# Transformer trunk: sparse and dilated attention, gated convolution, gated embedding, normalisation

A Trainium2 kernel in Tile, and a series of changes to it. Each change is traced through the code, then its result is given.

The kernel scales 512 tokens of width 1024 by the norm weights, splits activations and weights into high and low F32R parts, and forms the large projections from three matmuls per 128-row step in `mm3`. Most weights arrive on the sync queue through the three "raw" slots and are split, most of them into the eight "w" slots; PSUM results pass mainly through the pools `psl`, `pss`, `pst` and `pso`. `nsa_unit` runs compressed, selected and window attention per query block and group, and the loop over `j` runs three dilated attentions; the values and softmax statistics of the last two are reordered through `dv_dram` and `stat_dram`. Gated convolution, the output projection, the gated embedding and the final norm follow, the last stages using the `late` pool. The framework derives the semaphores from recorded tile accesses and hands out slots by tag.

## The inputs

The reference program's inputs, by name, type and shape:

~~~text
x: float32 [1, 512, 1024]
p: float32 [1, 1, 512, 256]
norm_mix: float32 [1, 1024]
w_in: float32 [1, 1024, 4114]
conv_w: float32 [1, 3, 256]
conv_b: float32 [1, 256]
cmp_pe: float32 [1, 2, 32, 64]
cmp_w1: float32 [1, 2, 2048, 64]
cmp_w2: float32 [1, 2, 64, 64]
w_out: float32 [1, 1024, 1024]
w_ple_gate: float32 [1, 1024, 1024]
w_ple_proj: float32 [1, 256, 1024]
norm_final: float32 [1024]
~~~

## The kernel

This version passes the check below.

~~~python
from contextlib import ExitStack
import concourse.bass as bass
import concourse.tile as tile
from concourse import mybir
from concourse.masks import make_identity
F32 = mybir.dt.float32
F32R = mybir.dt.float32r
AF = mybir.ActivationFunctionType
ALU = mybir.AluOpType
AX = mybir.AxisListType
PSUM = bass.MemoryType.PSUM
P = 128
T = 512
NT = T // P
D = 1024
KT = D // P
E = 64
G = 2
R = 3
NCMP = 31
PLE = 256
NEG = -1e30
EPS = 1e-6
QS = 0.125
FM = ["kc", "vc", "q0", "q1", "q2", "ks", "kw", "nz0", "nz1", "nz2",
      "dq0", "dk0", "dq1", "dk1", "dq2", "dk2",
      "ac0", "ah0", "ab0", "az0", "ac1", "ah1", "ab1", "az1",
      "dz0", "dz1", "dz2"]
NA = 2 * G * E + 18 + E
NB = 5 * E
NRING = 8
NPB = 5
def trunk(tc, ins, out):
    nc = tc.nc
    f32 = lambda ap: ap.bitcast(F32)
    with ExitStack() as ctx:
        const = ctx.enter_context(tc.tile_pool(name="const", bufs=1))
        xpool = ctx.enter_context(tc.tile_pool(name="xpool", bufs=1))
        ring = ctx.enter_context(tc.tile_pool(name="ring", bufs=1))
        keep = ctx.enter_context(tc.tile_pool(name="keep", bufs=1))
        gm = const.tile([P, KT], F32, name="gm")
        nc.scalar.dma_start(gm, ins["gm"])
        fm_raw = {}
        def load_fm(name):
            i = FM.index(name)
            raw = ring.tile([P, 1024], F32, name=f"raw_{name}", tag="raw", bufs=3)
            fm_raw[name] = raw
            nc.sync.dma_start(raw, ins["w_fm"][i])
        xraw = []
        for kt in range(KT):
            t = keep.tile([P, T], F32, name=f"xraw{kt}", tag="nk", bufs=14)
            nc.sync.dma_start(t, ins["xT"][kt])
            xraw.append(t)
            if kt == 0:
                load_fm("kc")
            if kt == 1:
                load_fm("vc")
        ident = const.tile([P, P], F32, name="ident")
        make_identity(nc, ident)
        ones = const.tile([P, P], F32, name="ones")
        nc.vector.memset(ones, 1.0)
        mhalf = const.tile([P, 1], F32, name="mhalf")
        nc.vector.memset(mhalf, -0.5)
        convw = const.tile([P, 2, 4], F32, name="convw")
        nc.scalar.dma_start(convw, ins["convw"])
        xh, xl = [], []
        sq = None
        with tc.tile_pool(name="sqp", bufs=1) as sqp:
            ssum = sqp.tile([P, T], F32, name="ssum")
            for kt in range(KT):
                h = xpool.tile([P, T], F32R, name=f"xh{kt}", tag=f"xh{kt}")
                nc.scalar.activation(h, xraw[kt], AF.Copy, scale=gm[:, kt:kt + 1])
                l = xpool.tile([P, T], F32R, name=f"xl{kt}", tag=f"xl{kt}")
                nc.vector.scalar_tensor_tensor(l, xraw[kt], gm[:, kt:kt + 1], f32(h),
                                               op0=ALU.mult, op1=ALU.subtract)
                xh.append(h)
                xl.append(l)
                if kt == 0:
                    nc.scalar.activation(ssum, xraw[kt], AF.Square)
                else:
                    sq = sqp.tile([P, T], F32, name=f"sq{kt}", tag="sq", bufs=2)
                    nc.gpsimd.tensor_tensor(out=sq, in0=xraw[kt], in1=xraw[kt], op=ALU.mult)
                    nc.gpsimd.tensor_tensor(out=ssum, in0=ssum, in1=sq, op=ALU.add)
            rstd = const.tile([P, T], F32, name="rstd")
            rcol = const.tile([P, NT], F32, name="rcol")
            with tc.tile_pool(name="psr", bufs=1, space=PSUM) as psr:
                pr = psr.tile([P, T], F32, name="pr")
                nc.tensor.matmul(pr, ones, ssum, start=True, stop=True)
                nc.vector.tensor_scalar(rstd, pr, 1.0 / D, EPS, op0=ALU.mult, op1=ALU.add)
                nc.gpsimd.tensor_tensor(out=rstd, in0=rstd, in1=mhalf.to_broadcast([P, T]), op=ALU.pow)
                pc = psr.tile([P, NT, P], F32, name="pc")
                for tt in range(NT):
                    nc.tensor.transpose(pc[:, tt, :], rstd[:, tt * P:(tt + 1) * P], ident)
                nc.vector.tensor_copy(rcol, pc[:, :, 0])
        mc = const.tile([P, T], F32, name="mc")
        nc.gpsimd.memset(mc, 0.0)
        nc.gpsimd.affine_select(out=mc, in_=mc, pattern=[[-1, T]], base=T - P, channel_multiplier=1,
                                compare_op=ALU.is_ge, fill=NEG)
        md0 = const.tile([P, 2 * P], F32, name="md0")
        nc.gpsimd.memset(md0, 0.0)
        nc.gpsimd.affine_select(out=md0, in_=md0, pattern=[[-1, 2 * P]], base=P, channel_multiplier=1,
                                compare_op=ALU.is_ge, fill=NEG)
        nc.gpsimd.affine_select(out=md0, in_=md0, pattern=[[1, 2 * P]], base=0, channel_multiplier=-1,
                                compare_op=ALU.is_ge, fill=NEG)
        md2 = const.tile([P, 4, 32], F32, name="md2")
        nc.gpsimd.memset(md2, 0.0)
        nc.gpsimd.affine_select(out=md2, in_=md2, pattern=[[-32, 4], [-1, 32]], base=0, channel_multiplier=1,
                                compare_op=ALU.is_ge, fill=NEG)
        nc.gpsimd.affine_select(out=md2, in_=md2, pattern=[[-32, 4], [0, 32]], base=0, channel_multiplier=1,
                                compare_op=ALU.is_ge, fill=NEG)
        nc.gpsimd.affine_select(out=md2, in_=md2, pattern=[[32, 4], [0, 32]], base=31, channel_multiplier=-1,
                                compare_op=ALU.is_ge, fill=NEG)
        mcmp = const.tile([P, NT, 32], F32, name="mcmp")
        nc.gpsimd.memset(mcmp, 0.0)
        nc.gpsimd.affine_select(out=mcmp, in_=mcmp, pattern=[[P, NT], [-16, 32]], base=-31, channel_multiplier=1,
                                compare_op=ALU.is_ge, fill=NEG)
        nsplit = [0]
        def split(hi, lo, src, eng=None):
            nc.scalar.copy(hi, src)
            if eng is None:
                nsplit[0] += 1
                eng = nc.gpsimd if nsplit[0] % 3 == 0 else nc.vector
            eng.tensor_tensor(out=lo, in0=src, in1=f32(hi), op=ALU.subtract)
        def ring_split(raw, n, nm):
            h = ring.tile([P, 1024], F32R, name=f"{nm}_h", tag="w", bufs=NRING)
            l = ring.tile([P, 1024], F32R, name=f"{nm}_l", tag="w", bufs=NRING)
            split(h[:, :n], l[:, :n], raw[:, :n])
            return h, l
        def mm3(ps, ah, al, bh, bl, first, last):
            nc.tensor.matmul(ps, ah, bh, start=first, stop=False)
            nc.tensor.matmul(ps, ah, bl, start=False, stop=False)
            nc.tensor.matmul(ps, al, bh, start=False, stop=last)
        vst = [keep.tile([P, NT, G, P], F32R, name=f"v{b}", tag="v", bufs=2) for b in range(2)]
        dvn = keep.tile([P, NT, 2, P], F32R, name="dvn")
        gts = const.tile([P, NT, G, R, 3], F32, name="gts")
        yh = [keep.tile([P, T], F32R, name=f"yh{k}", tag="ya", bufs=10) for k in range(5)]
        yl = [keep.tile([P, T], F32R, name=f"yl{k}", tag="ya", bufs=10) for k in range(5)]
        with ExitStack() as actx:
            att = actx.enter_context(tc.tile_pool(name="att", bufs=1))
            psl = actx.enter_context(tc.tile_pool(name="psl", bufs=2, space=PSUM))
            pss = actx.enter_context(tc.tile_pool(name="pss", bufs=3, space=PSUM))
            pst = actx.enter_context(tc.tile_pool(name="pst", bufs=2, space=PSUM))
            pso = actx.enter_context(tc.tile_pool(name="pso", bufs=1, space=PSUM))
            def tmp(nm):
                return att.tile([P, T + 4], F32, name=nm, tag="tmp", bufs=4)[:, :T]
            def lin_fm(name):
                if name not in fm_raw:
                    load_fm(name)
                h, l = ring_split(fm_raw[name], 1024, name)
                ps = psl.tile([P, T], F32, name=f"ps_{name}", tag="lin")
                for kt in range(KT):
                    c = slice(kt * P, (kt + 1) * P)
                    mm3(ps, h[:, c], l[:, c], xh[kt], xl[kt], kt == 0, kt == KT - 1)
                return ps
            def lin_tm(nm, width, evac):
                hs, ls = [], []
                for c in range(3):
                    k0 = 3 * c
                    k1 = min(KT, k0 + 3)
                    raw = ring.tile([P, 1024], F32, name=f"raw_{nm}{c}", tag="raw", bufs=3)
                    n = (k1 - k0) * width
                    nc.sync.dma_start(raw[:, :n], ins[nm][:, k0 * width:k1 * width])
                    h, l = ring_split(raw, n, f"{nm}{c}")
                    hs.append(h)
                    ls.append(l)
                for tt in range(NT):
                    ps = psl.tile([P, T], F32, name=f"ps_{nm}{tt}", tag="lin")
                    s = slice(tt * P, (tt + 1) * P)
                    for kt in range(KT):
                        h, l = hs[kt // 3], ls[kt // 3]
                        c = slice(kt % 3 * width, (kt % 3 + 1) * width)
                        mm3(ps[:, :width], xh[kt][:, s], xl[kt][:, s], h[:, c], l[:, c], kt == 0, kt == KT - 1)
                    evac(tt, ps)
            def evac_hl(dst, ps, tt):
                rc = rcol[:, tt:tt + 1]
                nc.scalar.activation(dst[:, :, 0:E], ps, AF.Copy, scale=rc)
                nc.vector.scalar_tensor_tensor(dst[:, :, E:P], ps, rc, f32(dst[:, :, 0:E]),
                                               op0=ALU.mult, op1=ALU.subtract)
            def evac_q(ps, nm, tag, bufs, pool, perm=None):
                t = tmp(f"t_{nm}")
                nc.vector.tensor_tensor(out=view(t, perm, False), in0=view(ps, perm, True),
                                        in1=view(rstd, perm, True), op=ALU.mult)
                res = []
                for s in range(2):
                    q = pool.tile([P, T], F32R, name=f"{nm}_{s}", tag=tag, bufs=bufs)
                    a, b = slice(s * E, (s + 1) * E), slice((1 - s) * E, (2 - s) * E)
                    nc.scalar.copy(q[a], t[a])
                    nc.vector.tensor_tensor(out=q[b], in0=t[a], in1=f32(q[a]), op=ALU.subtract)
                    res.append(q)
                return res
            def view(ap, perm, nat):
                if perm is None:
                    return ap
                if nat:
                    return ap.rearrange("p (i r) -> p r i", r=perm)
                return ap.rearrange("p (r i) -> p r i", r=perm)
            def evac_k(ps, nm, hi, lo, perm=None):
                t = tmp(f"t_{nm}")
                nc.vector.tensor_tensor(out=view(t, perm, False), in0=view(ps, perm, True),
                                        in1=view(rstd, perm, True), op=ALU.mult)
                for s in range(2):
                    a, b = slice(s * E, (s + 1) * E), slice((1 - s) * E, (2 - s) * E)
                    nc.scalar.copy(hi[s][a], t[a])
                    nc.scalar.dma_start(f32(hi[s][b]), f32(hi[s][a]))
                    nc.vector.tensor_tensor(out=lo[s][a], in0=t[a], in1=f32(hi[s][a]), op=ALU.subtract)
                    nc.scalar.dma_start(f32(lo[s][b]), f32(lo[s][a]))
            cmpA = []
            for i, nm in enumerate(("kc", "vc")):
                ps = lin_fm(nm)
                a32 = att.tile([P, 8, 66], F32, name=f"a32_{nm}", tag="d", bufs=10)
                nc.scalar.dma_start(a32[:, :, 64:66], ins["pe"][i])
                for g in range(G):
                    sp = slice(g * E, (g + 1) * E)
                    src = ps[sp].rearrange("p (m j t) -> p j m t", j=2, t=8)
                    rsv = rstd[sp].rearrange("p (m j t) -> p j m t", j=2, t=8)
                    for j in range(2):
                        nc.vector.tensor_tensor(
                            out=a32[j * E:(j + 1) * E, :, g * 32:(g + 1) * 32].rearrange("p t m -> p m t"),
                            in0=src[:, j], in1=rsv[:, j], op=ALU.mult)
                ah = att.tile([P, 8, 66], F32R, name=f"ah_{nm}", tag="d", bufs=10)
                al = att.tile([P, 8, 66], F32R, name=f"al_{nm}", tag="d", bufs=10)
                split(ah, al, a32, nc.vector)
                cmpA.append((ah, al))
            qst = [[None] * R for _ in range(G)]
            kch = [const.tile([P, G, 32], F32R, name=f"kc{c}") for c in range(2)]
            vcm = const.tile([32, G, P], F32R, name="vcm")
            def compress():
                w2 = const.tile([E, 3 * E], F32, name="w2")
                nc.sync.dma_start(w2, ins["w2"])
                for i in range(2):
                    ah, al = cmpA[i]
                    w1h = [att.tile([P, 4, P], F32R, name=f"w1h{i}{c}", tag="d", bufs=10) for c in range(2)]
                    w1l = [att.tile([P, 4, P], F32R, name=f"w1l{i}{c}", tag="d", bufs=10) for c in range(2)]
                    raw = ring.tile([P, 1024], F32, name=f"raw_w1{i}", tag="raw", bufs=3)
                    nc.sync.dma_start(raw, ins["w1"][i])
                    for c in range(2):
                        split(w1h[c], w1l[c], raw[:, c * 512:(c + 1) * 512].rearrange("p (a b) -> p a b", a=4))
                    pc = psl.tile([P, T], F32, name=f"pcmp{i}", tag="lin")
                    for t in range(8):
                        mm3(pc[:, :66], w1h[t // 4][:, t % 4], w1l[t // 4][:, t % 4], ah[:, t], al[:, t],
                            t == 0, t == 7)
                    up = const.tile([E, 66], F32, name=f"cup{i}")
                    nc.scalar.copy(up, pc[E:P, :66])
                    bc = const.tile([E, 1], F32, name=f"cbias{i}")
                    nc.vector.tensor_tensor(out=bc, in0=pc[0:E, 64:65], in1=up[:, 65:66], op=ALU.add)
                    z = const.tile([E, G, 32], F32, name=f"cz{i}")
                    lo3 = pc[0:E, 0:64].rearrange("p (g m) -> p g m", g=G)
                    up3 = up[:, 0:64].rearrange("p (g m) -> p g m", g=G)
                    nc.vector.memset(z, 0.0)
                    nc.vector.scalar_tensor_tensor(z[:, :, 0:NCMP], lo3[:, :, 0:NCMP], bc[:, 0:1], up3[:, :, 1:32],
                                                   op0=ALU.add, op1=ALU.add)
                    th = const.tile([E, G, 32], F32, name=f"cth{i}")
                    nc.scalar.activation(th, z, AF.Tanh, scale=0.5)
                    h1 = const.tile([E, G, 32], F32, name=f"ch1{i}")
                    nc.vector.scalar_tensor_tensor(h1, th, 1.0, z, op0=ALU.add, op1=ALU.mult)
                    p2 = psl.tile([P, T], F32, name=f"pcm2{i}", tag="lin")
                    if i == 0:
                        o = p2[:, 0:64]
                        nc.tensor.matmul(o, w2[:, 0:P], h1.rearrange("p g n -> p (g n)"), start=True, stop=True)
                        o3 = o.rearrange("p (g n) -> p g n", g=G)
                        nc.scalar.mul(kch[0], o3, 0.5)
                        nc.vector.scalar_tensor_tensor(kch[1], o3, 0.5, f32(kch[0]), op0=ALU.mult, op1=ALU.subtract)
                    else:
                        for g in range(G):
                            nc.tensor.matmul(p2[0:32, g * E:(g + 1) * E], h1[:, g, :], w2[:, P:P + E],
                                             start=True, stop=True)
                        o3 = p2[0:32, 0:P].rearrange("p (g n) -> p g n", g=G)
                        nc.scalar.mul(vcm[:, :, 0:E], o3, 0.5)
                        nc.vector.scalar_tensor_tensor(vcm[:, :, E:P], o3, 0.5, f32(vcm[:, :, 0:E]),
                                                       op0=ALU.mult, op1=ALU.subtract)
            for r in range(R):
                a, b = evac_q(lin_fm(f"q{r}"), f"q{r}", "nk", 14, keep)
                qst[0][r], qst[1][r] = a, b
                if r == 0:
                    compress()
            kb = []
            for nm in ("ks", "kw"):
                ps = lin_fm(nm)
                hi = [keep.tile([P, T], F32R, name=f"{nm}h{g}", tag="nk", bufs=14) for g in range(G)]
                lo = [keep.tile([P, T], F32R, name=f"{nm}l{g}", tag="nk", bufs=14) for g in range(G)]
                evac_k(ps, nm, hi, lo)
                kb.append((hi, lo))
            dv_dram = tc.dram_tile([T, 4, P], F32, name="dv_dram")
            def evac_a(tt, ps):
                v4 = ps[:, 0:2 * G * E].rearrange("p (b g d) -> p b g d", b=2, g=G)
                for b in range(2):
                    evac_hl(vst[b][:, tt], v4[:, b], tt)
                o = 2 * G * E
                th = const.tile([P, 18], F32, name=f"gth{tt}")
                gv = const.tile([P, 18], F32, name=f"gv{tt}")
                nc.vector.tensor_scalar(gv, ps[:, o:o + 18], rcol[:, tt:tt + 1], 0.5, op0=ALU.mult, op1=ALU.mult)
                nc.scalar.activation(th, gv, AF.Tanh)
                nc.vector.tensor_scalar(gts[:, tt].rearrange("p g r b -> p (g r b)"), th, 0.25, 0.25,
                                        op0=ALU.mult, op1=ALU.add)
                evac_hl(dvn[:, tt, 0:1], ps[:, o + 18:o + 18 + E].rearrange("p (h d) -> p h d", h=1), tt)
            lin_tm("w_a", NA, evac_a)
            zb = []
            def silu2(ps, nm):
                t = tmp(f"tz_{nm}")
                nc.vector.tensor_tensor(out=t, in0=ps, in1=rstd, op=ALU.mult)
                th = tmp(f"th_{nm}")
                nc.scalar.activation(th, t, AF.Tanh, scale=0.5)
                z = att.tile([P, T], F32, name=f"z_{nm}", tag="z", bufs=3)
                nc.vector.scalar_tensor_tensor(z, th, 1.0, t, op0=ALU.add, op1=ALU.mult)
                return z
            def nsa_unit(qb, g, ysum):
                nk = (qb + 1) * P
                qs = slice(qb * P, (qb + 1) * P)
                st = att.tile([P, 4, 3, R], F32, name=f"st{qb}{g}", tag="st", bufs=3)
                m, nm_, den, sc = (st[:, i] for i in range(4))
                pcm = pss.tile([P, T], F32, name=f"pc{qb}{g}", tag="s")
                c3 = pcm[:, 0:96].rearrange("p (r n) -> p r n", r=R)
                for r in range(R):
                    for c in range(2):
                        nc.tensor.matmul(c3[:, r], qst[g][r][:, qs], kch[c][:, g], start=c == 0, stop=c == 1)
                s_c = att.tile([P, R, 32], F32, name=f"sc{qb}{g}", tag="sc", bufs=3)
                nc.vector.tensor_tensor(out=s_c, in0=c3, in1=mcmp[:, qb:qb + 1, :].to_broadcast([P, R, 32]), op=ALU.add)
                nc.vector.tensor_reduce(out=m[:, 0], in_=s_c, axis=AX.X, op=ALU.max)
                nc.vector.tensor_scalar_max(m[:, 0], m[:, 0], -1e29)
                nc.vector.tensor_tensor(out=s_c, in0=s_c, in1=m[:, 0].unsqueeze(2).to_broadcast([P, R, 32]),
                                        op=ALU.subtract)
                nc.scalar.activation(s_c, s_c, AF.Exp, scale=QS)
                nc.vector.tensor_reduce(out=den[:, 0], in_=s_c, axis=AX.X, op=ALU.add)
                nc.vector.tensor_scalar_max(den[:, 0], den[:, 0], 1e-30)
                nc.vector.reciprocal(sc[:, 0], den[:, 0])
                nc.vector.tensor_tensor(out=sc[:, 0], in0=sc[:, 0], in1=gts[:, qb, g, :, 0], op=ALU.mult)
                nc.vector.tensor_tensor(out=s_c, in0=s_c, in1=sc[:, 0].unsqueeze(2).to_broadcast([P, R, 32]),
                                        op=ALU.mult)
                ss = {}
                def branch(b):
                    for r in range(R):
                        p_ = pss.tile([P, T], F32, name=f"s{qb}{g}{r}{b}", tag="s")
                        for c in range(2):
                            nc.tensor.matmul(p_[:, :nk], qst[g][r][:, qs], kb[b][c][g][:, :nk],
                                             start=c == 0, stop=c == 1)
                        s_ = att.tile([P, T], F32, name=f"p{qb}{g}{r}{b}", tag="p", bufs=NPB)
                        nc.vector.tensor_tensor_reduce(out=s_[:, :nk], in0=p_[:, :nk], in1=mc[:, T - nk:], scale=1.0,
                                                       scalar=NEG, op0=ALU.add, op1=ALU.max,
                                                       accum_out=m[:, 1 + b, r:r + 1])
                        nc.vector.tensor_scalar_mul(nm_[:, 1 + b, r:r + 1], m[:, 1 + b, r:r + 1], -QS)
                        nc.scalar.activation(s_[:, :nk], s_[:, :nk], AF.Exp, scale=QS, bias=nm_[:, 1 + b, r:r + 1],
                                             accum_out=den[:, 1 + b, r:r + 1])
                        ss[r, b] = s_
                    nc.vector.reciprocal(sc[:, 1 + b], den[:, 1 + b])
                    nc.vector.tensor_tensor(out=sc[:, 1 + b], in0=sc[:, 1 + b], in1=gts[:, qb, g, :, 1 + b],
                                            op=ALU.mult)
                    for r in range(R):
                        nc.vector.tensor_scalar_mul(ss[r, b][:, :nk], ss[r, b][:, :nk], sc[:, 1 + b, r:r + 1])
                po = pso.tile([P, R * P], F32, name=f"o{qb}{g}", tag="o")
                blocks = [(None, 0)] + [(b, k) for b in range(2) for k in range(qb + 1)]
                for i, (b, k) in enumerate(blocks):
                    if k == 0 and b is not None:
                        branch(b)
                    n = 32 if b is None else P
                    pt = pst.tile([P, R, P], F32, name=f"pt{qb}{g}{i}", tag="t")
                    for r in range(R):
                        src = s_c[:, r] if b is None else ss[r, b][:, k * P:(k + 1) * P]
                        nc.tensor.transpose(pt[:n, r], src, ident)
                    th = att.tile([P, R, P], F32R, name=f"pth{qb}{g}{i}", tag="pt", bufs=4)
                    tl = att.tile([P, R, P], F32R, name=f"ptl{qb}{g}{i}", tag="pt", bufs=4)
                    nc.scalar.copy(th[:n], pt[:n])
                    nc.vector.tensor_tensor(out=tl[:n], in0=pt[:n], in1=f32(th[:n]), op=ALU.subtract)
                    v = vcm[:, g] if b is None else vst[b][:, k, g]
                    last = i == len(blocks) - 1
                    nc.tensor.matmul(po, v, th[:n].rearrange("p r q -> p (r q)"), start=i == 0, stop=False)
                    nc.tensor.matmul(po, v, tl[:n].rearrange("p r q -> p (r q)"), start=False, stop=last)
                ot = tmp(f"ot{qb}{g}")
                nc.scalar.copy(ot[0:E, 0:R * P], po[E:P])
                sp = slice(g * E, (g + 1) * E)
                nc.vector.tensor_tensor(out=ysum[sp], in0=po[0:E], in1=ot[0:E, 0:R * P], op=ALU.add)
            for r in range(R):
                zb.append(silu2(lin_fm(f"nz{r}"), f"nz{r}"))
            for qb in range(NT):
                ysum = att.tile([P, R * P], F32, name=f"ysum{qb}", tag="ysum", bufs=2)
                for g in range(G):
                    nsa_unit(qb, g, ysum)
                qs = slice(qb * P, (qb + 1) * P)
                for r in range(R):
                    y = ysum[:, r * P:(r + 1) * P]
                    nc.vector.tensor_tensor(out=y, in0=y, in1=zb[r][:, qs], op=ALU.mult)
                    split(yh[2 + r][:, qs], yl[2 + r][:, qs], y, nc.vector)
            def evac_b(tt, ps):
                v = ps[:, 0:NB].rearrange("p (h d) -> p h d", h=5)
                evac_hl(dvn[:, tt, 1:2], v[:, 0:1], tt)
                dvs = att.tile([P, 4, P], F32R, name=f"dvs{tt}", tag="tmp", bufs=4)
                evac_hl(dvs, v[:, 1:5], tt)
                nc.scalar.dma_start(dv_dram[tt * P:(tt + 1) * P], f32(dvs))
            lin_tm("w_b", NB, evac_b)
            dvp = [keep.tile([P, NT, 2, P], F32R, name=f"dvp{j}", tag="v", bufs=2) for j in range(2)]
            nc.scalar.dma_start(f32(dvp[0]), dv_dram[:, 0:2].rearrange("(i r) h d -> i r h d", r=4))
            v2 = dv_dram[:, 2:4].rearrange("(i b r) h d -> r i b h d", b=4, r=4)
            for rb in range(4):
                nc.scalar.dma_start(f32(dvp[1][rb * 32:(rb + 1) * 32]), v2[rb])
            stat_dram = tc.dram_tile([2, T, 4], F32, name="stat_dram")
            nst = const.tile([P, 3, NT, 4], F32, name="nst")
            ds = [None] * 3
            ysumd = [None] * 3
            PERM = (None, 4, 16)
            for j in range(3):
                dq = evac_q(lin_fm(f"dq{j}"), f"dq{j}", "d", 10, att, PERM[j])
                hi = [att.tile([P, T], F32R, name=f"dkh{j}{s}", tag="d", bufs=10) for s in range(2)]
                lo = [att.tile([P, T], F32R, name=f"dkl{j}{s}", tag="d", bufs=10) for s in range(2)]
                evac_k(lin_fm(f"dk{j}"), f"dk{j}", hi, lo, PERM[j])
                stt = nst[:, 0] if j == 0 else const.tile([P, NT, 4], F32, name=f"dst{j}")
                nmx = const.tile([P, 2, NT], F32, name=f"dnm{j}")
                ys = keep.tile([P, T], F32, name=f"ysd{j}", tag="nk", bufs=14)
                for s in range(2):
                    pb = []
                    for blk in range(NT):
                        lo_k = 0 if j or blk == 0 else (blk - 1) * P
                        if j:
                            lo_k = blk * P
                        hi_k = (blk + 1) * P
                        n = hi_k - lo_k
                        if j == 0 or blk == 0:
                            if j or blk % 2 == 0:
                                p_ = pss.tile([P, T], F32, name=f"ds{j}{s}{blk}", tag="s")
                                off = 0
                                s_ = att.tile([P, T], F32, name=f"dp{j}{s}{blk}", tag="p", bufs=NPB)
                        qs = slice(blk * P, (blk + 1) * P)
                        o_ = slice(off, off + n)
                        off += n
                        for c in range(2):
                            nc.tensor.matmul(p_[:, o_], dq[s][:, qs], (hi, lo)[c][s][:, lo_k:hi_k],
                                             start=c == 0, stop=c == 1)
                        if j == 2:
                            mk = md2.rearrange("p a b -> p (a b)")
                        else:
                            mk = mc[:, T - P:] if n == P else md0
                        mcol = stt[:, blk, 2 * s:2 * s + 1]
                        nc.vector.tensor_tensor_reduce(out=s_[:, o_], in0=p_[:, o_], in1=mk, scale=1.0, scalar=NEG,
                                                       op0=ALU.add, op1=ALU.max, accum_out=mcol)
                        nc.vector.tensor_scalar_mul(nmx[:, s, blk:blk + 1], mcol, -QS)
                        nc.scalar.activation(s_[:, o_], s_[:, o_], AF.Exp, scale=QS, bias=nmx[:, s, blk:blk + 1],
                                             accum_out=stt[:, blk, 2 * s + 1:2 * s + 2])
                        pb.append((s_, o_.start, n))
                    po = pso.tile([P, T], F32, name=f"do{j}{s}", tag="o")
                    if j == 0:
                        pairs = [(0, 0), (1, 0), (1, 1), (2, 1), (2, 2), (3, 2), (3, 3)]
                    else:
                        pairs = [(i, i) for i in range(NT)]
                    v = dvn if j == 0 else dvp[j - 1]
                    for i0 in range(0, len(pairs), 4):
                        grp = pairs[i0:i0 + 4]
                        pt = pst.tile([P, 4, P], F32, name=f"dpt{j}{s}{i0}", tag="t")
                        for i, (qb, kb_) in enumerate(grp):
                            s_, o0, n = pb[qb]
                            o0 += n - P if kb_ == qb else 0
                            nc.tensor.transpose(pt[:, i], s_[:, o0:o0 + P], ident)
                        th = att.tile([P, 4, P], F32R, name=f"dth{j}{s}{i0}", tag="pt", bufs=4)
                        tl = att.tile([P, 4, P], F32R, name=f"dtl{j}{s}{i0}", tag="pt", bufs=4)
                        n = len(grp)
                        nc.scalar.copy(th[:, :n], pt[:, :n])
                        nc.vector.tensor_tensor(out=tl[:, :n], in0=pt[:, :n], in1=f32(th[:, :n]), op=ALU.subtract)
                        for i, (qb, kb_) in enumerate(grp):
                            f = kb_ == qb - 1 or qb == 0 or j > 0
                            l = kb_ == qb
                            o_ = po[:, qb * P:(qb + 1) * P]
                            nc.tensor.matmul(o_, v[:, kb_, s], th[:, i], start=f, stop=False)
                            nc.tensor.matmul(o_, v[:, kb_, s], tl[:, i], start=False, stop=l)
                    ot = tmp(f"dot{j}{s}")
                    nc.scalar.copy(ot[0:E], po[E:P])
                    nc.vector.tensor_tensor(out=view(ys[s * E:(s + 1) * E], PERM[j], True),
                                            in0=view(po[0:E], PERM[j], False), in1=view(ot[0:E], PERM[j], False),
                                            op=ALU.add)
                ysumd[j] = ys
                if j == 1:
                    nc.scalar.dma_start(stat_dram[0].rearrange("(i r) c -> i r c", r=4), stt)
                    nc.scalar.dma_start(nst[:, 1], stat_dram[0].rearrange("(q p) c -> p q c", p=P))
                if j == 2:
                    w = stat_dram[1].rearrange("(i b r) c -> r i b c", b=4, r=4)
                    for rb in range(4):
                        nc.scalar.dma_start(w[rb], stt[rb * 32:(rb + 1) * 32])
                    nc.scalar.dma_start(nst[:, 2], stat_dram[1].rearrange("(q p) c -> p q c", p=P))
            mst = nst.rearrange("p j q (s c) -> p j (q s) c", c=2)
            mm_, dd_ = mst[:, :, :, 0], mst[:, :, :, 1]
            mx = const.tile([P, 8], F32, name="mx")
            ex = const.tile([P, 3, 8], F32, name="ex")
            ed = const.tile([P, 3, 8], F32, name="ed")
            al = const.tile([P, 3, 8], F32, name="al")
            nc.vector.tensor_tensor(out=mx, in0=mm_[:, 0], in1=mm_[:, 1], op=ALU.max)
            nc.vector.tensor_tensor(out=mx, in0=mx, in1=mm_[:, 2], op=ALU.max)
            nc.vector.tensor_tensor(out=ex, in0=mm_, in1=mx.unsqueeze(1).to_broadcast([P, 3, 8]), op=ALU.subtract)
            nc.scalar.activation(ex, ex, AF.Exp, scale=QS)
            nc.vector.tensor_tensor(out=ed, in0=ex, in1=dd_, op=ALU.mult)
            nc.vector.tensor_tensor(out=mx, in0=ed[:, 0], in1=ed[:, 1], op=ALU.add)
            nc.vector.tensor_tensor(out=mx, in0=mx, in1=ed[:, 2], op=ALU.add)
            nc.vector.reciprocal(mx, mx)
            nc.vector.tensor_scalar_mul(mx, mx, 0.5)
            nc.vector.tensor_tensor(out=al, in0=ex, in1=mx.unsqueeze(1).to_broadcast([P, 3, 8]), op=ALU.mult)
            for j in range(3):
                pa = pss.tile([P, T], F32, name=f"pal{j}", tag="s")
                ab = tmp(f"ab{j}")
                nc.scalar.copy(ab.rearrange("p (q e) -> p q e", e=E), al[:, j].unsqueeze(2).to_broadcast([P, 8, E]))
                for qb in range(NT):
                    nc.tensor.transpose(pa[:, qb * P:(qb + 1) * P], ab[:, qb * P:(qb + 1) * P], ident)
                z = silu2(lin_fm(f"dz{j}"), f"dz{j}")
                nc.vector.tensor_tensor(out=z, in0=pa, in1=z, op=ALU.mult)
                nc.vector.tensor_tensor(out=ysumd[j], in0=ysumd[j], in1=z, op=ALU.mult)
                yh.append(keep.tile([P, T], F32R, name=f"yh{5 + j}", tag="nk", bufs=14))
                yl.append(keep.tile([P, T], F32R, name=f"yl{5 + j}", tag="nk", bufs=14))
                split(yh[5 + j], yl[5 + j], ysumd[j], nc.vector)
            for i in range(2):
                rstd2 = tmp(f"r2{i}")
                nc.gpsimd.tensor_tensor(out=rstd2, in0=rstd, in1=rstd, op=ALU.mult)
                cc = tmp(f"cc{i}")
                nc.vector.tensor_tensor(out=cc, in0=lin_fm(f"ac{i}"), in1=rstd2, op=ALU.mult)
                tp = att.tile([P, T + 4], F32, name=f"tp{i}", tag="tmp", bufs=4)
                nc.vector.memset(tp[:, 0:2], 0.0)
                nc.vector.tensor_tensor(out=tp[:, 2:T + 2], in0=lin_fm(f"ah{i}"), in1=cc, op=ALU.mult)
                a0 = tmp(f"cv{i}")
                nc.vector.tensor_scalar(a0, tp[:, 0:T], convw[:, i, 0:1], convw[:, i, 3:4], op0=ALU.mult, op1=ALU.add)
                for c in (1, 2):
                    nc.vector.scalar_tensor_tensor(a0, tp[:, c:c + T], convw[:, i, c:c + 1], a0,
                                                   op0=ALU.mult, op1=ALU.add)
                bb = tmp(f"bb{i}")
                nc.vector.tensor_tensor(out=bb, in0=lin_fm(f"ab{i}"), in1=rstd, op=ALU.mult)
                nc.vector.scalar_tensor_tensor(a0, a0, 0.5, bb, op0=ALU.mult, op1=ALU.mult)
                z = silu2(lin_fm(f"az{i}"), f"az{i}")
                nc.vector.tensor_tensor(out=a0, in0=a0, in1=z, op=ALU.mult)
                split(yh[i], yl[i], a0, nc.vector)
            xr = [[keep.tile([P, T], F32, name=f"xr{tt}{hf}", tag="nk", bufs=14) for hf in range(2)]
                  for tt in range(NT)]
            for tt in range(NT):
                for hf in range(2):
                    nc.sync.dma_start(xr[tt][hf], ins["x"][tt * P:(tt + 1) * P, hf * T:(hf + 1) * T])
            def load_half(nm, hf, k0, k1):
                res = {}
                for k in range(k0, k1, 2):
                    w = min(2, k1 - k)
                    raw = ring.tile([P, 1024], F32, name=f"raw_{nm}{hf}{k}", tag="raw", bufs=3)
                    nc.sync.dma_start(raw[:, :w * T].rearrange("p (k n) -> p k n", n=T),
                                      ins[nm][:, k:k + w, hf * T:(hf + 1) * T])
                    h, l = ring_split(raw, w * T, f"{nm}{hf}{k}")
                    for i in range(w):
                        res[k + i] = (h[:, i * T:(i + 1) * T], l[:, i * T:(i + 1) * T])
                return res
            for hf in range(2):
                wo = load_half("w_out", hf, 0, 5)
                for tt in range(NT):
                    s = slice(tt * P, (tt + 1) * P)
                    ps = psl.tile([P, T], F32, name=f"ph{hf}{tt}", tag="lin")
                    for k in range(5):
                        mm3(ps, yh[k][:, s], yl[k][:, s], wo[k][0], wo[k][1], k == 0, k == 4)
                    nc.vector.tensor_tensor(out=xr[tt][hf], in0=ps, in1=xr[tt][hf], op=ALU.add)
        with tc.tile_pool(name="late", bufs=1) as late, tc.tile_pool(name="psg", bufs=2, space=PSUM) as psg:
            nf = keep.tile([P, D], F32, name="nf", tag="v", bufs=2)
            nc.sync.dma_start(nf, ins["nf"].to_broadcast([P, D]))
            wo = [load_half("w_out", hf, 5, 8) for hf in range(2)]
            def load_late(nm, hf, kts, tag, bufs):
                res = {}
                for k in range(0, kts, 2):
                    raw = ring.tile([P, 1024], F32, name=f"raw_{nm}{hf}{k}", tag="raw", bufs=3)
                    nc.sync.dma_start(raw.rearrange("p (k n) -> p k n", n=T), ins[nm][:, k:k + 2, hf * T:(hf + 1) * T])
                    h = late.tile([P, 1024], F32R, name=f"{nm}{hf}{k}_h", tag=tag, bufs=bufs)
                    l = late.tile([P, 1024], F32R, name=f"{nm}{hf}{k}_l", tag=tag, bufs=bufs)
                    split(h, l, raw)
                    for i in range(2):
                        res[k + i] = (h[:, i * T:(i + 1) * T], l[:, i * T:(i + 1) * T])
                return res
            pth = [keep.tile([P, T], F32R, name=f"pth{k}", tag="ya", bufs=10) for k in range(2)]
            ptl = [keep.tile([P, T], F32R, name=f"ptl{k}", tag="ya", bufs=10) for k in range(2)]
            raw = ring.tile([P, 1024], F32, name="raw_pT", tag="raw", bufs=3)
            nc.sync.dma_start(raw.rearrange("p (k n) -> p k n", n=T), ins["pT"])
            for k in range(2):
                split(pth[k], ptl[k], raw[:, k * T:(k + 1) * T])
            wp = [load_late("w_proj", hf, 2, "wp", 4) for hf in range(2)]
            wg = [load_late("w_gate", 0, KT, "wg", 8)]
            hth, htl = [], []
            for tt in range(NT):
                s = slice(tt * P, (tt + 1) * P)
                hth.append([])
                htl.append([])
                for hf in range(2):
                    ps = psg.tile([P, T], F32, name=f"pi{hf}{tt}", tag="a", bufs=2)
                    for k in range(5, 8):
                        mm3(ps, yh[k][:, s], yl[k][:, s], wo[hf][k][0], wo[hf][k][1], k == 5, k == 7)
                    nc.vector.tensor_tensor(out=xr[tt][hf], in0=ps, in1=xr[tt][hf], op=ALU.add)
                    pt = psg.tile([P, 4, P], F32, name=f"pht{hf}{tt}", tag="t", bufs=2)
                    for k in range(4):
                        nc.tensor.transpose(pt[:, k], xr[tt][hf][:, k * P:(k + 1) * P], ident)
                    hh = xpool.tile([P, 4, P], F32R, name=f"hth{tt}{hf}", tag=f"xh{2 * tt + hf}")
                    hl = xpool.tile([P, 4, P], F32R, name=f"htl{tt}{hf}", tag=f"xl{2 * tt + hf}")
                    nc.scalar.copy(hh, pt)
                    nc.vector.tensor_tensor(out=hl, in0=pt, in1=f32(hh), op=ALU.subtract)
                    hth[tt] += [hh[:, k] for k in range(4)]
                    htl[tt] += [hl[:, k] for k in range(4)]
            wg.append(load_half("w_gate", 1, 0, KT))
            ssq = late.tile([P, NT, 2], F32, name="ssq")
            rf = late.tile([P, NT], F32, name="rf")
            for hf in range(2):
                for tt in range(NT):
                    s = slice(tt * P, (tt + 1) * P)
                    pp = psg.tile([P, T], F32, name=f"pp{hf}{tt}", tag="p", bufs=2)
                    for k in range(2):
                        mm3(pp, pth[k][:, s], ptl[k][:, s], wp[hf][k][0], wp[hf][k][1], k == 0, k == 1)
                    pg = psg.tile([P, T], F32, name=f"pg{hf}{tt}", tag="g", bufs=2)
                    for k in range(KT):
                        mm3(pg, hth[tt][k], htl[tt][k], wg[hf][k][0], wg[hf][k][1], k == 0, k == KT - 1)
                    th = late.tile([P, T], F32, name=f"gth{hf}{tt}", tag="lt", bufs=3)
                    nc.scalar.activation(th, pg, AF.Tanh, scale=0.5)
                    nc.vector.scalar_tensor_tensor(th, th, 1.0, pp, op0=ALU.add, op1=ALU.mult)
                    h2 = xr[tt][hf]
                    nc.vector.scalar_tensor_tensor(h2, th, 0.5, h2, op0=ALU.mult, op1=ALU.add)
                    nc.scalar.activation(th, h2, AF.Square, accum_out=ssq[:, tt, hf:hf + 1])
                    if hf == 1:
                        rc = rf[:, tt:tt + 1]
                        nc.vector.tensor_tensor(out=rc, in0=ssq[:, tt, 0:1], in1=ssq[:, tt, 1:2], op=ALU.add)
                        nc.vector.tensor_scalar(rc, rc, 1.0 / D, EPS, op0=ALU.mult, op1=ALU.add)
                        nc.gpsimd.tensor_tensor(out=rc, in0=rc, in1=mhalf, op=ALU.pow)
                        for q in range(2):
                            hq = xr[tt][q]
                            nc.vector.scalar_tensor_tensor(hq, hq, rc, nf[:, q * T:(q + 1) * T],
                                                           op0=ALU.mult, op1=ALU.mult)
                            nc.sync.dma_start(out[s, q * T:(q + 1) * T], hq)
def _layout(x, p, norm_mix, w_in, conv_w, conv_b, cmp_pe, cmp_w1, cmp_w2,
            w_out, w_ple_gate, w_ple_proj, norm_final):
    import numpy as np
    c = np.ascontiguousarray
    (x, p, norm_mix, w_in, conv_w, conv_b, cmp_pe, cmp_w1, cmp_w2, w_out, w_ple_gate, w_ple_proj, norm_final) = (
        np.asarray(a) for a in (x, p, norm_mix, w_in, conv_w, conv_b, cmp_pe, cmp_w1, cmp_w2,
                                w_out, w_ple_gate, w_ple_proj, norm_final))
    x, p, w = x[0], p[0, 0], w_in[0]
    base = dict(ab=0, ac=256, ah=512, az=768, nq=1024, kc=1408, vc=1536, ks=1664, vs=1792, kw=1920, vw=2048,
                ng=2176, nz=2194, dq=2578, dk=2962, dv=3346, dz=3730)
    def cols(name):
        if name in base:
            return np.arange(base[name], base[name] + P)
        i = int(name[-1])
        if name[0] == "q" or name[:2] == "nz":
            b = base["nq" if name[0] == "q" else "nz"]
            return np.concatenate([np.arange(b + h * E, b + (h + 1) * E) for h in (i, i + R)])
        return np.arange(base[name[:2]] + i * P, base[name[:2]] + (i + 1) * P)
    def rows(m):
        return c(m.reshape(-1, P, m.shape[1]).transpose(1, 0, 2))
    r = lambda a, n: np.arange(base[a], base[a] + n)
    ca = np.concatenate([r("vs", P), r("vw", P), r("ng", 18), r("dv", E)])
    cb = r("dv", 6 * E)[E:]
    wo = w_out[0]
    head = lambda h: np.arange(256 + h * E, 256 + (h + 1) * E)
    order = np.concatenate([np.arange(256)] + [np.concatenate([head(q), head(q + R)]) for q in range(R)]
                           + [np.arange(640, 1024)])
    return {
        "xT": c(x.T.reshape(KT, P, T)),
        "x": c(x),
        "gm": c(norm_mix[0].reshape(KT, P).T),
        "w_fm": np.stack([rows(w[:, cols(n)]).reshape(P, KT * P) for n in FM]),
        "w_a": rows(w[:, ca]).reshape(P, -1),
        "w_b": rows(w[:, cb]).reshape(P, -1),
        "convw": c(np.concatenate([conv_w[0], conv_b[0][None]]).reshape(4, 2, P).transpose(2, 1, 0)),
        "pe": c(cmp_pe[0].reshape(2, 2, 2, 8, E).transpose(0, 2, 4, 3, 1).reshape(2, P, 8, 2)),
        "w1": c(cmp_w1[0].reshape(2, 2, 2, 8, E, E).transpose(0, 2, 4, 3, 1, 5).reshape(2, P, 8 * P)),
        "w2": c(np.concatenate([cmp_w2[0, 0], cmp_w2[0, 0], cmp_w2[0, 1]], axis=1)),
        "w_out": rows(wo[order]),
        "w_gate": rows(w_ple_gate[0]),
        "w_proj": rows(w_ple_proj[0]),
        "pT": c(p.T.reshape(2, P, T).transpose(1, 0, 2)),
        "nf": c(norm_final[None]),
    }
def kernel(x, p, norm_mix, w_in, conv_w, conv_b, cmp_pe, cmp_w1, cmp_w2, w_out, w_ple_gate, w_ple_proj, norm_final):
    import concourse.bacc as bacc
    from concourse.bass_utils import run_bass_kernel_spmd
    arrays = _layout(x, p, norm_mix, w_in, conv_w, conv_b, cmp_pe, cmp_w1, cmp_w2,
                     w_out, w_ple_gate, w_ple_proj, norm_final)
    nc = bacc.Bacc("TRN2", target_bir_lowering=False, num_devices=1)
    ins = {k: nc.dram_tensor(f"in_{k}", a.shape, mybir.dt.from_np(a.dtype), kind="ExternalInput").ap()
           for k, a in arrays.items()}
    out = nc.dram_tensor("out", (T, D), F32, kind="ExternalOutput").ap()
    with tile.TileContext(nc) as tc:
        trunk(tc, ins, out)
    res = run_bass_kernel_spmd(nc, [{f"in_{k}": a for k, a in arrays.items()}], core_ids=[0])
    return res.results[0]["out"][None]
~~~

## The check

Each version is built for the chip and then run in the instruction-level simulator with its race detector on. The run must end, and the outputs must be finite and agree with the reference within bounds. A version can fail by a data race (a PSUM bank conflict among them), a semaphore race, a deadlock, NaN or inf, wrong values, a read of memory that it has not written, or a refusal by the build. The simulator fills memory that was never written with NaN and refuses most reads of bytes that still belong to an earlier tile. Tile gives a tile its slot at its first write; tiles of one tag take their slots in the order in which the code first writes them, while other ready work may be reordered; a deadlock over slots is found when the kernel is built.

## Change 1, to the kernel above

~~~diff
--- before.py
+++ after.py
@@ -321,14 +321,9 @@
                                         op=ALU.subtract)
                 nc.scalar.activation(s_c, s_c, AF.Exp, scale=QS)
                 nc.vector.tensor_reduce(out=den[:, 0], in_=s_c, axis=AX.X, op=ALU.add)
-                nc.vector.tensor_scalar_max(den[:, 0], den[:, 0], 1e-30)
-                nc.vector.reciprocal(sc[:, 0], den[:, 0])
-                nc.vector.tensor_tensor(out=sc[:, 0], in0=sc[:, 0], in1=gts[:, qb, g, :, 0], op=ALU.mult)
-                nc.vector.tensor_tensor(out=s_c, in0=s_c, in1=sc[:, 0].unsqueeze(2).to_broadcast([P, R, 32]),
-                                        op=ALU.mult)
                 ss = {}
-                def branch(b):
-                    for r in range(R):
+                for r in range(R):
+                    for b in range(2):
                         p_ = pss.tile([P, T], F32, name=f"s{qb}{g}{r}{b}", tag="s")
                         for c in range(2):
                             nc.tensor.matmul(p_[:, :nk], qst[g][r][:, qs], kb[b][c][g][:, :nk],
@@ -341,16 +336,17 @@
                         nc.scalar.activation(s_[:, :nk], s_[:, :nk], AF.Exp, scale=QS, bias=nm_[:, 1 + b, r:r + 1],
                                              accum_out=den[:, 1 + b, r:r + 1])
                         ss[r, b] = s_
-                    nc.vector.reciprocal(sc[:, 1 + b], den[:, 1 + b])
-                    nc.vector.tensor_tensor(out=sc[:, 1 + b], in0=sc[:, 1 + b], in1=gts[:, qb, g, :, 1 + b],
-                                            op=ALU.mult)
-                    for r in range(R):
+                nc.vector.tensor_scalar_max(den[:, 0], den[:, 0], 1e-30)
+                nc.vector.reciprocal(sc, den)
+                nc.vector.tensor_tensor(out=sc, in0=sc, in1=gts[:, qb, g].rearrange("p r b -> p b r"), op=ALU.mult)
+                nc.vector.tensor_tensor(out=s_c, in0=s_c, in1=sc[:, 0].unsqueeze(2).to_broadcast([P, R, 32]),
+                                        op=ALU.mult)
+                for r in range(R):
+                    for b in range(2):
                         nc.vector.tensor_scalar_mul(ss[r, b][:, :nk], ss[r, b][:, :nk], sc[:, 1 + b, r:r + 1])
                 po = pso.tile([P, R * P], F32, name=f"o{qb}{g}", tag="o")
                 blocks = [(None, 0)] + [(b, k) for b in range(2) for k in range(qb + 1)]
                 for i, (b, k) in enumerate(blocks):
-                    if k == 0 and b is not None:
-                        branch(b)
                     n = 32 if b is None else P
                     pt = pst.tile([P, R, P], F32, name=f"pt{qb}{g}{i}", tag="t")
                     for r in range(R):
~~~

The change merges the two branch passes of nsa_unit into one loop over heads and branches, and normalises all three branches together before the transposes. Two things are to be checked: whether the s_ tiles of tag "p" held at once in a unit fit in NPB slots, and whether the single reciprocal and the rearranged gts view give each sc entry its own denominator and gate.

The merged loop makes one s_ tile per pair (r, b): 3 heads times 2 branches, 6 tiles of tag "p" with `bufs=NPB`, and NPB is 5. In code order (0,0), (0,1), (1,0), (1,1) and (2,0) take the five slots. A tile leaves only after its last readers, the `tensor_scalar_mul` by sc and the transposes, all of which now stand after the whole loop.

The sixth tile, (2,1), is first written by its `tensor_tensor_reduce`, which waits for a slot. Its Exp, which writes den[:, 2, 2], waits for that write. `nc.vector.reciprocal(sc, den)` reads all of den and waits for that Exp. The scaling of the five resident tiles waits for sc, their transposes wait for the scaling, and no slot is released. The circle is closed in the first unit, qb = 0 and g = 0.

The reciprocal itself covers [P, 3, R], and the "p r b -> p b r" view pairs sc[b, r] with gate (r, b), so that place holds. The schedule still deadlocks on tag "p".

Verdict: it deadlocks.

Result: the version deadlocked.

~~~text
DeadlockException: Deadlock detected!
Tile dk0_h_2184 (needed by I-2186, InstTensorCopy from kernel.py::119) is waiting for a slot of tag 'w' of pool 'ring' (bufs=8); all of that tag's slots are held by dq0_h_2141, dq0_l_2142, w_b0_h_1990, w_b0_l_1991, w_b1_h_1996, w_b1_l_1997, w_b2_h_2002, w_b2_l_2003.
Tile p0021_954 (needed by I-955, InstCustomDveAnt from kernel.py::332) is waiting for a slot of tag 'p' of pool 'att' (bufs=5); all of that tag's slots are held by p0000_919, p0001_926, p0010_933, p0011_940, p0020_947.
Tile raw_dq2_2518 (needed by I-2519, InstDMACopy from kernel.py::48) is waiting for a slot of tag 'raw' of pool 'ring' (bufs=3); all of that tag's slots are held by raw_dk0_2182, raw_dk1_2386, raw_dq1_2343.
[cut]
~~~

## Change 2, to the kernel above

~~~diff
--- before.py
+++ after.py
@@ -384,13 +384,13 @@
                 evac_hl(dvn[:, tt, 1:2], v[:, 0:1], tt)
                 dvs = att.tile([P, 4, P], F32R, name=f"dvs{tt}", tag="tmp", bufs=4)
                 evac_hl(dvs, v[:, 1:5], tt)
-                nc.scalar.dma_start(dv_dram[tt * P:(tt + 1) * P], f32(dvs))
+                nc.sync.dma_start(dv_dram[tt * P:(tt + 1) * P], f32(dvs))
             lin_tm("w_b", NB, evac_b)
             dvp = [keep.tile([P, NT, 2, P], F32R, name=f"dvp{j}", tag="v", bufs=2) for j in range(2)]
-            nc.scalar.dma_start(f32(dvp[0]), dv_dram[:, 0:2].rearrange("(i r) h d -> i r h d", r=4))
+            nc.sync.dma_start(f32(dvp[0]), dv_dram[:, 0:2].rearrange("(i r) h d -> i r h d", r=4))
             v2 = dv_dram[:, 2:4].rearrange("(i b r) h d -> r i b h d", b=4, r=4)
             for rb in range(4):
-                nc.scalar.dma_start(f32(dvp[1][rb * 32:(rb + 1) * 32]), v2[rb])
+                nc.sync.dma_start(f32(dvp[1][rb * 32:(rb + 1) * 32]), v2[rb])
             stat_dram = tc.dram_tile([2, T, 4], F32, name="stat_dram")
             nst = const.tile([P, 3, NT, 4], F32, name="nst")
             ds = [None] * 3
~~~

The change issues the DMAs that write dv_dram and load dvp from it on the sync queue instead of the scalar queue. Two things are to be checked: whether both dvp loads wait for all four evac_b writes to dv_dram to land, and whether the dvp loads' wait for the "v" slots of vst holds back no sync load that nsa_unit still needs.

evac_b runs for four values of tt, and each call writes 128 rows of dv_dram, 512 together. The dvp[0] load reads columns 0:2 of all 512 rows; each of the four dvp[1] loads reads rows strided by 4, which touches all four written blocks. dv_dram is a `tc.dram_tile`, so each load is a recorded read after those writes and is held for their completion semaphores. The order therefore does not rest on the queue, and both loads see landed data.

The two dvp tiles share tag "v", `bufs=2`, with vst[0] and vst[1], so their loads wait for the last `nc.tensor.matmul(po, v, ...)` of the units. Those matmuls need kc, vc, q0 to q2, ks, kw, the compression weights and w_a, and through the two ysum slots also nz0 to nz2, all loaded on sync earlier in the code.

The large weights of that list share tag "raw", whose tiles are first written in code order, ahead of w_b. w2 has a slot of its own, but dvs takes its "tmp" slot after the ot of every unit, so even the first dv_dram write follows the units, which need w2. The dvp loads depend on evac_b, hence on the w_b loads, and so stand behind these. Only dilated-attention loads and later ones can follow them, and no unit reads those.

Verdict: it passes the check.

Result: the version passed the check.

## Change 3, to the kernel above

~~~diff
--- before.py
+++ after.py
@@ -321,14 +321,9 @@
                                         op=ALU.subtract)
                 nc.scalar.activation(s_c, s_c, AF.Exp, scale=QS)
                 nc.vector.tensor_reduce(out=den[:, 0], in_=s_c, axis=AX.X, op=ALU.add)
-                nc.vector.tensor_scalar_max(den[:, 0], den[:, 0], 1e-30)
-                nc.vector.reciprocal(sc[:, 0], den[:, 0])
-                nc.vector.tensor_tensor(out=sc[:, 0], in0=sc[:, 0], in1=gts[:, qb, g, :, 0], op=ALU.mult)
-                nc.vector.tensor_tensor(out=s_c, in0=s_c, in1=sc[:, 0].unsqueeze(2).to_broadcast([P, R, 32]),
-                                        op=ALU.mult)
                 ss = {}
-                def branch(b):
-                    for r in range(R):
+                for r in range(R):
+                    for b in range(2):
                         p_ = pss.tile([P, T], F32, name=f"s{qb}{g}{r}{b}", tag="s")
                         for c in range(2):
                             nc.tensor.matmul(p_[:, :nk], qst[g][r][:, qs], kb[b][c][g][:, :nk],
@@ -341,16 +336,17 @@
                         nc.scalar.activation(s_[:, :nk], s_[:, :nk], AF.Exp, scale=QS, bias=nm_[:, 1 + b, r:r + 1],
                                              accum_out=den[:, 1 + b, r:r + 1])
                         ss[r, b] = s_
-                    nc.vector.reciprocal(sc[:, 1 + b], den[:, 1 + b])
-                    nc.vector.tensor_tensor(out=sc[:, 1 + b], in0=sc[:, 1 + b], in1=gts[:, qb, g, :, 1 + b],
-                                            op=ALU.mult)
-                    for r in range(R):
+                nc.vector.tensor_scalar_max(den[:, 0], den[:, 0], 1e-30)
+                nc.vector.reciprocal(sc, den)
+                nc.vector.tensor_tensor(out=sc, in0=sc, in1=gts[:, qb, g].rearrange("p r b -> p b r"), op=ALU.mult)
+                nc.vector.tensor_tensor(out=s_c, in0=s_c, in1=sc[:, 0].unsqueeze(2).to_broadcast([P, R, 32]),
+                                        op=ALU.mult)
+                for r in range(R):
+                    for b in range(2):
                         nc.vector.tensor_scalar_mul(ss[r, b][:, :nk], ss[r, b][:, :nk], sc[:, 1 + b, r:r + 1])
                 po = pso.tile([P, R * P], F32, name=f"o{qb}{g}", tag="o")
                 blocks = [(None, 0)] + [(b, k) for b in range(2) for k in range(qb + 1)]
                 for i, (b, k) in enumerate(blocks):
-                    if k == 0 and b is not None:
-                        branch(b)
                     n = 32 if b is None else P
                     pt = pst.tile([P, R, P], F32, name=f"pt{qb}{g}{i}", tag="t")
                     for r in range(R):
@@ -524,7 +520,7 @@
             for tt in range(NT):
                 for hf in range(2):
                     nc.sync.dma_start(xr[tt][hf], ins["x"][tt * P:(tt + 1) * P, hf * T:(hf + 1) * T])
-            def load_half(nm, hf, k0, k1):
+            def load_half(nm, hf, k0, k1, n, pool=None):
                 res = {}
                 for k in range(k0, k1, 2):
                     w = min(2, k1 - k)
@@ -536,7 +532,7 @@
                         res[k + i] = (h[:, i * T:(i + 1) * T], l[:, i * T:(i + 1) * T])
                 return res
             for hf in range(2):
-                wo = load_half("w_out", hf, 0, 5)
+                wo = load_half("w_out", hf, 0, 5, n=1)
                 for tt in range(NT):
                     s = slice(tt * P, (tt + 1) * P)
                     ps = psl.tile([P, T], F32, name=f"ph{hf}{tt}", tag="lin")
@@ -544,9 +540,9 @@
                         mm3(ps, yh[k][:, s], yl[k][:, s], wo[k][0], wo[k][1], k == 0, k == 4)
                     nc.vector.tensor_tensor(out=xr[tt][hf], in0=ps, in1=xr[tt][hf], op=ALU.add)
         with tc.tile_pool(name="late", bufs=1) as late, tc.tile_pool(name="psg", bufs=2, space=PSUM) as psg:
-            nf = keep.tile([P, D], F32, name="nf", tag="v", bufs=2)
+            nf = late.tile([P, D], F32, name="nf")
             nc.sync.dma_start(nf, ins["nf"].to_broadcast([P, D]))
-            wo = [load_half("w_out", hf, 5, 8) for hf in range(2)]
+            wo = [load_half("w_out", hf, 5, 8, n=1) for hf in range(2)]
             def load_late(nm, hf, kts, tag, bufs):
                 res = {}
                 for k in range(0, kts, 2):
@@ -558,14 +554,13 @@
                     for i in range(2):
                         res[k + i] = (h[:, i * T:(i + 1) * T], l[:, i * T:(i + 1) * T])
                 return res
-            pth = [keep.tile([P, T], F32R, name=f"pth{k}", tag="ya", bufs=10) for k in range(2)]
-            ptl = [keep.tile([P, T], F32R, name=f"ptl{k}", tag="ya", bufs=10) for k in range(2)]
+            pth = late.tile([P, 2, T], F32R, name="pth")
+            ptl = late.tile([P, 2, T], F32R, name="ptl")
             raw = ring.tile([P, 1024], F32, name="raw_pT", tag="raw", bufs=3)
             nc.sync.dma_start(raw.rearrange("p (k n) -> p k n", n=T), ins["pT"])
-            for k in range(2):
-                split(pth[k], ptl[k], raw[:, k * T:(k + 1) * T])
+            split(pth, ptl, raw.rearrange("p (k n) -> p k n", n=T))
             wp = [load_late("w_proj", hf, 2, "wp", 4) for hf in range(2)]
-            wg = [load_late("w_gate", 0, KT, "wg", 8)]
+            wg = [load_late("w_gate", 0, KT, "wg", 16)]
             hth, htl = [], []
             for tt in range(NT):
                 s = slice(tt * P, (tt + 1) * P)
@@ -585,7 +580,7 @@
                     nc.vector.tensor_tensor(out=hl, in0=pt, in1=f32(hh), op=ALU.subtract)
                     hth[tt] += [hh[:, k] for k in range(4)]
                     htl[tt] += [hl[:, k] for k in range(4)]
-            wg.append(load_half("w_gate", 1, 0, KT))
+            wg.append(load_late("w_gate", 1, KT, "wg", 16))
             ssq = late.tile([P, NT, 2], F32, name="ssq")
             rf = late.tile([P, NT], F32, name="rf")
             for hf in range(2):
@@ -593,7 +588,7 @@
                     s = slice(tt * P, (tt + 1) * P)
                     pp = psg.tile([P, T], F32, name=f"pp{hf}{tt}", tag="p", bufs=2)
                     for k in range(2):
-                        mm3(pp, pth[k][:, s], ptl[k][:, s], wp[hf][k][0], wp[hf][k][1], k == 0, k == 1)
+                        mm3(pp, pth[:, k, s], ptl[:, k, s], wp[hf][k][0], wp[hf][k][1], k == 0, k == 1)
                     pg = psg.tile([P, T], F32, name=f"pg{hf}{tt}", tag="g", bufs=2)
                     for k in range(KT):
                         mm3(pg, hth[tt][k], htl[tt][k], wg[hf][k][0], wg[hf][k][1], k == 0, k == KT - 1)
~~~

The change merges the branch passes of nsa_unit into one loop, adds parameters to load_half, and moves nf, pth, ptl and the second w_gate half into the late pool. Two things are to be checked: whether the s_ tiles of tag "p" held at once in a unit fit in NPB slots, and whether late with sixteen "wg" buffers fits in SBUF beside the open pools.

The merged loop creates 3*2 = 6 s_ tiles of tag "p" before any is scaled, and NPB is 5. The sixth tile's Exp supplies the last entry of den, the single reciprocal waits for it, and the five holders wait for sc. That is a slot circle. It is found only when the schedule is made, on leaving `with tile.TileContext(nc) as tc:`; the pools must already fit while trunk itself is being built, so the second place decides first.

Per partition, late holds nf 4 KiB, pth and ptl 8 KiB, "wp" 4*4 = 16 KiB, "wg" 16*4 = 64 KiB, "lt" 3*2 = 6 KiB and two small tiles, just over 98 KiB. att is closed by then, but four pools stay open. xpool has 16*2 = 32 KiB, ring 3*4 + 8*4 = 44 KiB, and keep 28 + 8 + 4 + 20 = 60 KiB.

That is 136 KiB before const. The Trainium skill's SBUF page gives 224 KiB per partition, about 208 usable, and 136 + 98 = 234 exceeds both. The pool "late" cannot be placed, so the build refuses the kernel.

Verdict: the build refuses it.

Result: the version was refused by the build.

~~~text
ValueError: Not enough space for pool "late" with 98.0625 kb per partition, max_allocated=0 in MemoryType.SB. There was 58.59375 kb per partition left
  Pool allocated at kernel.py:542
  line 665, in kernel: trunk(tc, ins, out)
  line 36, in trunk: with ExitStack() as ctx:
~~~
